# A change to a kernel

A Trainium2 kernel in raw Bass. Each change is traced through the code before it is run; then its result is given, and at the end why.

## The inputs

From the reference program:

~~~python
D_MODEL = 1024
BATCH = 1
SEQ = 1024
DEPTH = 1
MIX_WIDTH = D_MODEL // 2
HG_KEY_DIM = 128
HG_HEADS = MIX_WIDTH // HG_KEY_DIM
HG_VAL_DIM = MIX_WIDTH // HG_HEADS
HG_KEY_WIDTH = HG_HEADS * HG_KEY_DIM
HG_WIDTH = HG_HEADS * HG_VAL_DIM
HG_CHUNK = 64
DIFF_HEAD_DIM = 64
DIFF_HEADS = MIX_WIDTH // (2 * DIFF_HEAD_DIM)
DIFF_QK_WIDTH = DIFF_HEADS * 2 * DIFF_HEAD_DIM
DIFF_V_WIDTH = DIFF_HEADS * 2 * DIFF_HEAD_DIM
Q_BLOCK = 128
IN_WIDTH = 2 * HG_KEY_WIDTH + 2 * HG_WIDTH + 2 * DIFF_QK_WIDTH + 2 * DIFF_V_WIDTH + 2 * D_MODEL
RMS_EPS = 1e-6
kernel_name = "hybrid_hgrn2_diffattn_gated_block"
_drawn_inputs = setup_inputs
def setup_inputs(seed: int = 0) -> dict:
    key = jax.random.key(seed)
    ks = jax.random.split(key, 20)
    f32 = jnp.float32
    n = lambda k, shape, s: jax.random.normal(k, shape, f32) * s
    return {
        "x": n(ks[0], (BATCH, SEQ, D_MODEL), 1.0),
        "c": n(ks[1], (BATCH, D_MODEL), 1.0),
        "w_ada": n(ks[2], (DEPTH, D_MODEL, 3 * D_MODEL), D_MODEL ** -0.5),
        "b_ada": n(ks[3], (DEPTH, 3 * D_MODEL), 0.01),
        "g_pre": 1.0 + n(ks[4], (DEPTH, D_MODEL), 0.02),
        "g_post": 1.0 + n(ks[5], (DEPTH, D_MODEL), 0.02),
        "w_in": n(ks[6], (DEPTH, D_MODEL, IN_WIDTH), D_MODEL ** -0.5),
        "lb_logits": n(ks[7], (DEPTH + 1, HG_KEY_WIDTH), 0.5),
        "hg_norm_gain": 1.0 + n(ks[8], (DEPTH, HG_WIDTH), 0.02),
        "lambda_q1": n(ks[9], (DEPTH, DIFF_HEAD_DIM), 0.1),
        "lambda_k1": n(ks[10], (DEPTH, DIFF_HEAD_DIM), 0.1),
        "lambda_q2": n(ks[11], (DEPTH, DIFF_HEAD_DIM), 0.1),
        "lambda_k2": n(ks[12], (DEPTH, DIFF_HEAD_DIM), 0.1),
        "diff_norm_gain": 1.0 + n(ks[13], (DEPTH, DIFF_V_WIDTH), 0.02),
        "w_branch_a": n(ks[14], (DEPTH, HG_WIDTH, D_MODEL), HG_WIDTH ** -0.5),
        "w_branch_b": n(ks[15], (DEPTH, DIFF_V_WIDTH, D_MODEL), DIFF_V_WIDTH ** -0.5),
        "w_out": n(ks[16], (DEPTH, D_MODEL, D_MODEL), D_MODEL ** -0.5),
    }
def setup_inputs(seed=0):
    import zlib
    import numpy as np
    out = dict(_drawn_inputs(seed))
    spreads = {}
    factors = {'b_ada': 3.826,
     'g_pre': 3.243,
     'g_post': 13.595,
     'hg_norm_gain': 31.342,
     'lambda_q1': 27.691,
     'lambda_k1': 41.558,
     'lambda_k2': 37.352,
     'diff_norm_gain': 38.007,
     'lambda_q2': 8.0}
    for name, (base, spread) in spreads.items():
        noise = np.random.default_rng([zlib.crc32(name.encode()), seed]).standard_normal(out[name].shape)
        drawn = base * np.exp(spread * noise) if base else spread * noise
        out[name] = __import__('jax').numpy.asarray(drawn.astype(out[name].dtype))
    for name, factor in factors.items():
        out[name] = (out[name] * factor).astype(out[name].dtype)
    return out
~~~

## The kernel

This version passes the check below. Parts that the changes do not touch are left out, as marked.

~~~python
from contextlib import ExitStack
import numpy as np
import concourse.bass as bass
from concourse import mybir
ALU = mybir.AluOpType
ACT = mybir.ActivationFunctionType
AX_X = mybir.AxisListType.X
F32 = mybir.dt.float32
F32R = mybir.dt.float32r
I32 = mybir.dt.int32
P = 128
D = 1024
S = 1024
KT = D // P
NT = S // P
HALF = 512
HEADS = 4
MIX = 512
LEVELS = [1, 2, 4, 8, 16, 32, 64]
EPS = 1e-6
LAM_INIT = 0.8 - 0.6 * 1.0
NEG = -1e30
BIG = 2.0 ** 64
DOWN = 2.0 ** -8
UP = 2.0 ** 16
RS = 2.0 ** -12
OVER = P / (RS * 2.0 ** 128)
RS_HALF = 2.0 ** -6
SCRATCH = 1024
BASE = {"q": 0, "f": 512, "i": 1024, "hg": 1536, "dq": 2048, "dk": 2560, "dv": 3072, "dg": 3584,
        "ma": 4096, "mb": 5120}
PAIRS = [("f", "q"), ("i", "hg"), ("dv", "dq"), ("dk", "dg")]
GROUPS = 4 * (HEADS + 2)
PROD = 7
STEPS = GROUPS * PROD
ROUND = 4 * PROD
M1, M2, M6, M5, M7, M3, M4 = range(PROD)
COPIED = (M1, M6, M5, M4)
ADDED = (M2, M7, M3)
def tile_of(g, j):
    r, pair = divmod(g, 4)
    if r < HEADS:
        return PAIRS[pair][j], r
    return ("ma" if r == HEADS else "mb"), 2 * pair + j
def at_product(r, kind_pair, x):
    return PROD * (4 * r + kind_pair) + x
def use(n):
    return n - 6
def slot(v):
    return v % 4 if v < 8 else (v - 8) % 3
def ring_at(v):
    return v - 3 if v < 11 else v - 2
def high_on_act(g):
    return g >= 2
def act_highs(v):
    return v - use(2 * PROD)
def pool_highs(v):
    return v
def act_reads(n):
    return sum((m % PROD) in COPIED for m in range(n + 1))
def dve_reads(n):
    return sum((m % PROD) in ADDED for m in range(2 * PROD, n + 1))
SLOTS = 2 * STEPS
ROUND_SLOTS = 2 * ROUND
ROWS = [7, 6, 5, 4, 3, 2, 1, 0]
QK_AT = [2, 7, 12, 17, 22, 27, 32, 36]
EXP_AT = [4, 9, 14, 19, 24, 29, 34, 37]
COMB_AT = [6, 11, 16, 21, 26, 31, 35, 39]
TR_AT = [(8, 9), (13, 14), (18, 19), (23, 24), (28,), (33,), (37,), (41,)]
PV_AT = [11, 16, 21, 26, 30, 35, 39, 43]
DVT_AT = (0, 3)
SSB_AT = (34, 49)
CLIPB_AT, SQB_AT, OVERB_AT, ROOTB_AT, FINB_AT = (30, 47), (31, 48), (42, 51), (45, 54), (46, 55)
GATEB_AT, MULB_AT = (10, 13), (11, 14)
F_AT = (10, 13)
LEV_AT = [18, 23, 28, 32, 37, 41, 45, 48]
VT_AT, KT_AT, ST_AT, O_AT, SSA_AT = (21, 26), (50, 51), (53, 54), (56, 57), (61, 63)
CLIPA_AT, SQA_AT, OVERA_AT, ROOTA_AT, FINA_AT = (58, 59), (59, 60), (63, 70), (73, 73), (75, 76)
GATEA_AT, MULA_AT = (25, 28), (26, 29)
GATEA_0, MULA_0 = (30, 33), (31, 34)
SUM_HIGH_AT = {16: M6, 20: M5, 24: M7, 28: M4}
SUM_LOW_AT = {17: M6, 21: M5, 26: M7, 30: M4}
EVICT_AT = {19: (2, 0), 23: (2, 1), 27: (3, 0), 29: (3, 1)}
PIECES = [(0, 2), (2, 4), (4, 8)]
def units(m):
    out = []
    for h in range(HEADS):
        s = m - ROUND_SLOTS * (h + 1)
        for name, at in (("dvt", DVT_AT), ("ssb", SSB_AT)):
            out += [(name, h, z) for z in range(2) if s == at[z]]
        for p, i in enumerate(ROWS):
            if s == PV_AT[p]:
                out.append(("pv", h, i))
            if s == QK_AT[p]:
                out.append(("qk", h, i))
            out += [("tr", h, 2 * i + half) for half, at in enumerate(TR_AT[p]) if s == at]
    for h in range(HEADS):
        s = m - ROUND_SLOTS * h
        if s in LEV_AT:
            out.append(("lev", h, LEV_AT.index(s)))
        for name, at in (("vt", VT_AT), ("kt", KT_AT), ("st", ST_AT), ("o", O_AT), ("ssa", SSA_AT)):
            out += [(name, h, z) for z in range(2) if s == at[z]]
    return out
def attention(m, at):
    return [(h, z) for h in range(HEADS) for z in range(len(at)) if m == ROUND_SLOTS * (h + 1) + at[z]]
def recurrence(m, at, first=None):
    return [(h, z) for h in range(HEADS) for z in range(len(at))
            if m == ROUND_SLOTS * h + (first if first and h == 0 else at)[z]]
ORDER = [u for m in range(SLOTS) for u in units(m)]
AT = {u: n for n, u in enumerate(ORDER)}
BANK_Y = {"ssa": "act", "pv": "act", "kt": "act", "o": "act", "lev": "dve", "st": "dve"}
BANK_X = {"tr": "act", "vt": "act", "dvt": "act", "ssb": "act"}
def row_no(h, i):
    return NT * h + NT - 1 - i
def before(u, names):
    return sum(x[0] in names for x in ORDER[:AT[u]])
def y_act(u):
    return before(u, [k for k, e in BANK_Y.items() if e == "act"])
def y_dve(u):
    return before(u, [k for k, e in BANK_Y.items() if e == "dve"])
def x_act(u):
    return before(u, list(BANK_X))
Y_ALL_ACT = sum(BANK_Y.get(u[0]) == "act" for u in ORDER)
Y_ALL_DVE = sum(BANK_Y.get(u[0]) == "dve" for u in ORDER)
X_ALL = sum(u[0] in BANK_X for u in ORDER)
def tr_count(rows):
    h, p = divmod(rows, NT)
    return 12 * h + p + min(p, 4)
def build(nc, x, c, w_ada, b_ada, g_pre, g_post, w_in, lb_logits, hg_norm_gain, lambda_q1, lambda_k1,
          lambda_q2, lambda_k2, diff_norm_gain, w_branch_a, w_branch_b, w_out, out):
    ctx = ExitStack()
    with ctx:
        BLOCK = 4096
        START = SCRATCH + 128
        def block_at(name, at, n=1, dt=F32, shape=None):
            return nc.alloc_sbuf_tensor_at(name, shape or [P, int(n * 1024)], dt, offset=START + int(at * BLOCK))
# ... lines 137 to 139 left out
        ADA_AT = [[8 + kk / 2 for kk in range(KT)], [12 + kk / 2 for kk in range(KT)],
                  [4 + kk for kk in range(KT)]]
        ada = [[block_at(f"ada{p}_{kk}", ADA_AT[p][kk], (b - a) / 4) for kk in range(KT)]
               for p, (a, b) in enumerate(PIECES)]
        acc = block_at("acc", 36, 2)
        sq_x = block_at("sq_x", 38)
        x_in = block_at("x_in", 20, 8)
# ... lines 147 to 178 left out
        Y_AT = [36, 38, 40, 41, 43, 37, 39, 42]
# ... lines 180 to 189 left out
        WO_RAW = [24, 25, 26, 27, 12, 13, 14, 15]
        WO_HI = [0, 1, 2, 3, 4, 5, 6, 7]
# ... lines 192 to 199 left out
        def small(name, n, dt=F32):
            t = nc.alloc_sbuf_tensor_at(name, [P, n], dt, offset=small_at[0])
            small_at[0] += 4 * ((n + 7) // 8 * 8)
            return t
        ident = small("ident", P)
        causal = small("causal", P)
        ones = small("ones", P)
# ... lines 207 to 209 left out
        def col(n):
            used[0] += n
            return cols[:, used[0] - n:used[0]]
        c_col, b_mod, b_gate = col(KT), col(2 * KT), col(KT)
        pre_col, post_col = col(KT), col(KT)
        gain_a, gain_b, lb_raw = col(HEADS), col(HEADS), col(2 * HEADS)
        VECS = used[0]
        vec_cols = cols[:, 0:VECS]
        c_sig, c_silu, gate_col = col(KT), col(KT), col(KT)
# ... lines 219 to 226 left out
        ss_o, r_o, t_o = col(NT), col(NT), col(1)
        assert used[0] <= 256
        o_dram = [nc.dram_tensor(f"o_kept{b}", [HEADS, P, S], F32).ap() for b in "ab"]
        pj = [ctx.enter_context(nc.psum_tensor(f"pj{n}", [P, HALF], F32)) for n in range(2)]
        sp = ctx.enter_context(nc.psum_tensor("sp", [P, 2, 1024], F32))
        bx = ctx.enter_context(nc.psum_tensor("bx", [P, HALF], F32))
        by = ctx.enter_context(nc.psum_tensor("by", [P, HALF], F32))
        def sem(name):
            return ctx.enter_context(nc.semaphore(name))
        s_small = sem("s_small")
        s_vect = sem("s_vect")
        s_vec = sem("s_vec")
        s_lam = sem("s_lam")
        s_xl = [sem(f"s_xl{n}") for n in range(NT)]
        s_ada = [[sem(f"s_ada{p}_{kk}") for kk in range(KT // 2)] for p in range(2)]
        s_const = sem("s_const")
        s_sigc = sem("s_sigc")
# ... lines 244 to 246 left out
        s_rx = sem("s_rx")
        s_rsq = sem("s_rsq")
        s_xna, s_xnb = sem("s_xna"), sem("s_xnb")
        s_xtr = sem("s_xtr")
        s_xt = sem("s_xt")
        s_acc = sem("s_acc")
        s_modp = sem("s_modp")
        s_mod = sem("s_mod")
        s_lb = sem("s_lb")
        s_gain = sem("s_gain")
        s_dv = sem("s_dv")
        s_b, s_bh, s_bl = sem("s_b"), sem("s_bh"), sem("s_bl")
# ... lines 259 to 265 left out
        s_wlo = sem("s_wlo")
        s_first = sem("s_first")
        s_proj = sem("s_proj")
# ... lines 269 to 325 left out
        mod_bank = sp[:, 1, HALF:2 * HALF]
        first_banks = [[by[:, :], bx[:, :]], [pj[0][:, :], pj[1][:, :]],
                       [sp[:, 0, 0:HALF], sp[:, 0, HALF:2 * HALF]], [sp[:, 1, 0:HALF], mod_bank]]
        XT_BANKS = [0, 1, 2, 3, 4, 5, 6, 0, 4, 5, 6, 4, 5, 6, 4, 5]
        xt_bank = [[first_banks[j][th] for th in range(2) for j in range(4)][n] for n in XT_BANKS]
        def part(t, n):
            return t[:, n * HALF:(n + 1) * HALF]
        def home(g, j, half):
            name, n = tile_of(g, j)
            buf = {"f": f, "q": q, "i": stage, "hg": gate_a, "dq": dq, "dk": dk, "dv": stage, "dg": gate_b,
                   "ma": y[n % KT], "mb": sb[n % KT]}[name]
            return part(buf, half)
        def y_free(eng, e):
            eng.wait_ge(s_unit["o"], 2 * HEADS)
            if e == 4:
                eng.wait_ge(s_unit["dvt"], 2 * HEADS)
            elif e == 5:
                eng.wait_ge(s_unit["ssa"], 2 * HEADS)
            elif e in (3, 7):
                eng.wait_ge(s_oah, 2 * HEADS)
        @block.sync
        def _(sp_):
            def load_w(g):
                for m in range(4):
                    j, kh = divmod(m, 2)
                    name, n = tile_of(g, j)
                    base = BASE[name] + P * n
                    sp_.dma_start(w_raw[g % 2][m][:, :].rearrange("p (k n) -> p k n", k=4),
                                  w_in_v[:, 4 * kh:4 * kh + 4, base:base + P]).then_inc(s_wq[g % 2][m], 16)
            def load_wb(m):
                b, mm = divmod(m, KT)
                if m >= 2:
                    sp_.wait_ge(s_wblo, m - 1)
                src = (w_branch_a if b == 0 else w_branch_b)[0].rearrange("(k p) n -> p k n", p=P)
                sp_.dma_start(wb_raw[m % 2][:, :].rearrange("p (k n) -> p k n", k=HEADS),
                              src[:, :, mm * P:(mm + 1) * P]).then_inc(s_wb[m % 2], 16)
            def load_half(g, kh):
                for j in range(2):
                    name, n = tile_of(g, j)
                    base = BASE[name] + P * n
                    sp_.dma_start(w_raw[g][2 * j + kh][:, :].rearrange("p (k n) -> p k n", k=4),
                                  w_in_v[:, 4 * kh:4 * kh + 4, base:base + P]).then_inc(s_wq[g][2 * j + kh], 16)
            w_mod = w_ada[0, :, 0:2 * D].rearrange("k (z f) -> k z f", z=2)
            for half in range(2):
                for t in range(4 * half, 4 * half + 4):
                    sp_.dma_start(x_in[:, t * D:(t + 1) * D], x_v[t * P:(t + 1) * P, :]).then_inc(s_xl[t], 16)
                load_half(half, 0)
            for p, (a, b) in enumerate(PIECES):
                for kk in range(KT):
                    if p == 2 and kk == 0:
                        sp_.wait_ge(s_acc, KT)
                    sp_.dma_start(ada[p][kk][:, :].rearrange("p (z f) -> p z f", z=2),
                                  w_mod[kk * P:(kk + 1) * P, :, a * P:b * P]).then_inc(s_ada[p % 2][kk // 2], 16)
            for half in range(2):
                load_half(half, 1)
            for n, t in enumerate((lambda_q1, lambda_k1, lambda_q2, lambda_k2)):
                sp_.dma_start(lam_in[:, n, :], t.to_broadcast([P, 64])).then_inc(s_lam, 16)
            for g in range(2, GROUPS):
                sp_.wait_ge(s_wlo, 6 if g == 2 else use(PROD * (g - 1)))
                load_w(g)
                if g == 3:
                    sp_.wait_ge(s_bl, 16)
                    sp_.wait_ge(s_t4, 1)
                    sp_.wait_ge(s_t3, 1)
# ... lines 390 to 401 left out
            for b in range(2):
                sp_.wait_ge(s_kept[b], 16 * HEADS)
            sp_.wait_ge(s_wlo, use(PROD * (GROUPS - 1)))
            load_wb(0)
            load_wb(1)
            sp_.wait_ge(s_proj, use(STEPS - PROD + M1) + 1)
            for h in range(HEADS):
                sp_.dma_start(o_raw[0][h][:, :], o_dram[0][h]).then_inc(s_or[0], 16)
            sp_.wait_ge(s_proj, use(STEPS - PROD + M5) + 1)
            for h in range(HEADS):
                sp_.dma_start(o_raw[1][h][:, :], o_dram[1][h]).then_inc(s_or[1], 16)
            sp_.wait_ge(s_proj, use(STEPS - 1) + 1)
            for kk in range(4):
                sp_.dma_start(wo_raw[kk][:, :], w_out[0, kk * P:(kk + 1) * P, :]).then_inc(s_wo[kk], 16)
# ... lines 416 to 434 left out
        N_IDENT = 10 + 1
        N_CONST = 10 + 2 + 6 + 6
        @block.gpsimd
        def _(pool):
            def select(view, pattern, base, mult, fill, op=ALU.is_ge):
                pool.affine_select(out=view, in_=view, compare_op=op, fill=fill, base=base,
                                   pattern=pattern, channel_multiplier=mult).then_inc(s_const, 1)
                done[0] += 1
# ... lines 443 to 455 left out
            def combine(dst, a, b, op):
                if sums[0]:
                    pool.wait_ge(s_wsum, sums[0])
                pool.tensor_tensor(dst[:, :], a[:, :], b[:, :], op).then_inc(s_wsum, 1)
                sums[0] += 1
                pool.wait_ge(s_wsum, sums[0])
            def ring_free(v):
                if v >= 4:
                    pool.wait_ge(s_proj, ring_at(v))
            def high(v, raw):
                pool.tensor_copy(w_hi[slot(v)][:, :], raw[:, :]).then_inc(s_whi, 1)
            def low(v, g, raw):
                if high_on_act(g):
                    pool.wait_ge(s_whj, act_highs(v) + 1)
                else:
                    pool.wait_ge(s_whi, pool_highs(v) + 1)
                pool.tensor_tensor(w_lo[slot(v)][:, :], raw[:, :], w_hi[slot(v)][:, :].bitcast(F32),
                                   ALU.subtract).then_inc(s_wlo, 1)
            def split(v, g, raw):
                if not high_on_act(g):
                    high(v, raw)
                low(v, g, raw)
            def first_sum(g):
                for e in (0, 2):
                    pool.wait_ge(s_wq[g % 2][e], 16 * (g // 2 + 1))
                combine(w_raw[g % 2][2], w_raw[g % 2][0], w_raw[g % 2][2], ALU.subtract)
# ... lines 482 to 519 left out
            def wb_low(m):
                z = m % 2
                pool.wait_ge(s_wb[z], 16 * (m // 2 + 1))
                if m >= 2:
                    pool.wait_ge(s_unit["br"], 2 * (m - 1))
                else:
                    pool.wait_ge(s_kept[0], 16 * HEADS)
                pool.tensor_copy(wb_hi[z][:, :], wb_raw[z][:, :]).then_inc(s_wbhi, 1)
                pool.wait_ge(s_wbhi, m + 1)
                pool.tensor_tensor(wb_lo[z][:, :], wb_raw[z][:, :], wb_hi[z][:, :].bitcast(F32),
                                   ALU.subtract).then_inc(s_wblo, 1)
            def wo_low(kk):
                pool.wait_ge(s_wohi, kk + 1)
                pool.tensor_tensor(wo_lo[kk][:, :], wo_raw[kk][:, :], wo_hi[kk][:, :].bitcast(F32),
                                   ALU.subtract).then_inc(s_wolo, 1)
# ... lines 535 to 541 left out
        def _(pe):
            def unit(u):
# ... lines 544 to 632 left out
                last.then_inc(s_unit[name], 1)
            pe.wait_ge(s_const, N_IDENT)
            pe.wait_ge(s_small, 7 * 16)
            pe.transpose(mod_bank[:, 0:VECS], vec_rows[0:VECS, :], ident[0:VECS, 0:VECS]).then_inc(s_vect, 1)
            def x_block(n):
                half, kk = divmod(n, KT)
                if n == 0:
                    pe.wait_ge(s_xna, 4)
                elif n == KT:
                    pe.wait_ge(s_xnb, 4)
                if n == 7:
                    pe.wait_ge(s_xt, 1)
                elif n >= 8:
                    pe.wait_ge(s_xt, n - 3 if n < 11 else n - 2)
                for t in range(4):
                    last = pe.transpose(xt_bank[n][:, t * P:(t + 1) * P],
                                        x_in[:, (4 * half + t) * D + kk * P:(4 * half + t) * D + (kk + 1) * P], ident[:, :])
                last.then_inc(s_xtr, 1)
            def mod_columns(p):
                a, b = PIECES[p]
                pe.wait_ge(s_acc, KT * (p + 1))
                if p:
                    pe.wait_ge(s_mod, p)
                for z in range(2):
                    for e in range(a, b):
                        c0 = 2 * P * a + z * P * (b - a) + P * (e - a)
                        last = pe.matmul(mod_bank[:, KT * z + e:KT * z + e + 1], acc[:, c0:c0 + P], ones[:, 0:1],
                                         start=True, stop=True)
                last.then_inc(s_modp, 1)
            def first_product(j, kh, th, kk):
                ks = slice(kk * P, (kk + 1) * P)
                v = 4 * kh + j
                bank, wh, wl = first_banks[j][th], w_hi[slot(v)][:, ks], w_lo[slot(v)][:, ks]
                m = ((M1, M7), (M2, M3))[kh][th]
                first, last = kh == 0 and kk == 0, kh == 1 and kk == 3
                pe.matmul(bank, wh, part(b_hi[m], kk), start=first, stop=False, skip_group_check=True)
                pe.matmul(bank, wh, part(b_lo[m], kk), start=False, stop=False, skip_group_check=True)
                return pe.matmul(bank, wl, part(b_hi[m], kk), start=False, stop=last, skip_group_check=True)
            for n in range(KT):
                x_block(n)
            pe.wait_ge(s_const, N_CONST)
            pe.wait_ge(s_vec, 1)
            mod_columns(0)
            pe.wait_ge(s_xt, KT)
            for _ in range(2):
                pe.matmul(first_banks[3][0], ident[:, :], sc[:, 0:HALF], start=True, stop=True)
            for kk in range(4):
                pe.wait_ge(s_bl, kk + 1)
                for j in range(4):
                    if kk == 0:
                        pe.wait_ge(s_wlo, j + 1)
                    first_product(j, 0, 0, kk)
                if kk == 0:
                    mod_columns(1)
                elif kk < 3:
                    for n in range(4):
                        x_block(KT + 4 * (kk - 1) + n)
            mod_columns(2)
            pe.wait_ge(s_xt, 2 * KT)
            for j in range(4):
                if j == 3:
                    pe.wait_ge(s_mod, len(PIECES))
                for kk in range(4):
                    if j == 0:
                        pe.wait_ge(s_bl, 4 + kk + 1)
                    last = first_product(j, 0, 1, kk)
                last.then_inc(s_proj, 1)
            for j, th in ((0, 0), (1, 0), (0, 1), (1, 1)):
                pe.wait_ge(s_wlo, 5 + j)
                for kk in range(4):
                    if j == 0:
                        pe.wait_ge(s_bl, 8 + 4 * th + kk + 1)
                    last = first_product(j, 1, th, kk)
                last.then_inc(s_proj if th else s_first, 1)
            for n in range(16):
                if n < PROD * 2:
                    for u in units(2 * PROD + n):
                        unit(u)
                j, th, kk = 2 + n // 8, n // 4 % 2, n % 4
                if n % 8 == 0:
                    pe.wait_ge(s_wlo, 5 + j)
                last = first_product(j, 1, th, kk)
                if kk == 3:
                    last.then_inc(s_proj if th else s_first, 1)
            def product(n, half):
                g, m = divmod(n, PROD)
                v = use(n)
                if half == 0:
# ... lines 721 to 724 left out
                    else:
                        pe.wait_ge(s_pjd, dve_reads(n - 2))
                    pe.wait_ge(s_wlo, v + 1)
                    if g == 2 and m in (M6, M5, M7, M4):
                        pe.wait_ge(s_blo[m], 1)
# ... lines 730 to 736 left out
                if half == 1:
                    last.then_inc(s_proj, 1)
            for m in range(4 * PROD, SLOTS):
                if m == 53:
# ... lines 741 to 794 left out
        def _(act):
# ... lines 796 to 800 left out
            def square(t):
                act.wait_ge(s_xl[t], 16)
                if t:
                    act.wait_ge(s_ssx, t)
                act.activation(sq_x[:, :], x_in[:, t * D:(t + 1) * D], ACT.Square,
                               accum_out=ss_x[:, t:t + 1]).then_inc(s_ssx, 1)
            def root(half):
                act.wait_ge(s_rx, half + 1)
                r = r_x[:, 4 * half:4 * half + 4]
                act.activation(r, r, ACT.Sqrt, scale=RS_HALF * RS_HALF).then_inc(s_rsq, 1)
            def scale_x(t):
                x_t = x_in[:, t * D:(t + 1) * D]
                act.activation(x_t, x_t, ACT.Copy, scale=r_x[:, t:t + 1]).then_inc(s_xnb, 1)
            def x_out(n):
                half, kk = divmod(n, KT)
                act.wait_ge(s_xtr, n + 1)
                act.activation(part(xq[kk // 4][half], kk % 4), xt_bank[n], ACT.Copy).then_inc(s_xt, 1)
            HI_OF = ((M1, M7), (M2, M3))
            def affine(e):
                kh, th, kk = e // 8, e // 4 % 2, e % 4
                t = part(xq[kh][th], kk)
                act.wait_ge(s_xt, KT * th + 4 * kh + kk + 1)
                act.activation(t, t, ACT.Identity, scale=mod_s[:, 4 * kh + kk:4 * kh + kk + 1],
                               bias=mod_b[:, 4 * kh + kk:4 * kh + kk + 1]).then_inc(s_b, 1)
            def block_high(e):
                kh, th, kk = e // 8, e // 4 % 2, e % 4
                act.wait_ge(s_b, e + 1)
                act.activation(part(b_hi[HI_OF[kh][th]], kk), part(xq[kh][th], kk), ACT.Copy).then_inc(s_bh, 1)
            def blocks(e0, e1):
                affine(e0)
                for e in range(e0 + 1, e1):
                    affine(e)
                    block_high(e - 1)
                block_high(e1 - 1)
            square(0)
            square(1)
            act.wait_ge(s_vec, 1)
            act.activation(c_sig, c_col, ACT.Sigmoid).then_inc(s_sigc, 1)
            act.wait_ge(s_lb, 1)
            act.activation(lb, lb_diff, ACT.Sigmoid).then_inc(s_sigc, 1)
            act.activation(one_less_lb, lb_diff, ACT.Sigmoid, scale=-1.0).then_inc(s_sigc, 1)
            square(2)
            square(3)
            root(0)
            for t in range(4, NT):
                square(t)
            root(1)
            act.wait_ge(s_rsq, 2)
            for n in range(4):
                x_out(n)
            scale_x(4)
            x_out(4)
            x_out(5)
            scale_x(5)
            x_out(6)
            x_out(7)
            act.wait_ge(s_mod, 1)
            blocks(0, 2)
            scale_x(6)
            scale_x(7)
            act.wait_ge(s_mod, 2)
            blocks(2, 4)
            for n in range(KT, KT + 4):
                x_out(n)
            blocks(4, 5)
            for n in range(KT + 4, 2 * KT):
                x_out(n)
            blocks(5, 8)
            act.wait_ge(s_mod, 3)
            blocks(8, 16)
            def first_out(j, th):
                if th:
                    act.wait_ge(s_proj, 5 + j)
                else:
                    act.wait_ge(s_first, j + 1)
                act.activation(part((f, q, stage, gate_a)[j], th), first_banks[j][th], ACT.Copy).then_inc(s_pja, 1)
            def sum_high(m, raw):
                act.activation(b_hi[m][:, :], raw[:, :], ACT.Copy).then_inc(s_bhi[m], 1)
            def event(n):
                g, m = divmod(n, PROD)
                r = g // 4
                if m not in COPIED:
                    return
                act.wait_ge(s_proj, use(n) + 1)
                bank = pj[n % 2]
                if m == M1:
# ... lines 887 to 917 left out
            def gate_sig(gate, half):
                if gates[0]:
                    act.wait_ge(s_gm, gates[0])
                act.activation(sig[:, :], part(gate, half), ACT.Sigmoid).then_inc(s_gs, 1)
                gates[0] += 1
# ... lines 923 to 942 left out
            def merge_gate(g, m, j, half):
                if m == M4:
                    act.wait_ge(s_pja, act_reads(PROD * g + m))
                else:
                    act.wait_ge(s_pjd, dve_reads(PROD * g + m))
                act.activation(home(g, j, half), home(g, j, half), ACT.Sigmoid).then_inc(s_ms, 1)
# ... lines 949 to 1014 left out
            def o_high(b):
                act.wait_ge(s_or[b], 16 * HEADS)
                act.wait_ge(s_proj, use(STEPS - PROD + (M2 if b == 0 else M7)) + 1)
                for h in range(HEADS):
                    act.activation(o_hi[b][:, h * S:(h + 1) * S], o_raw[b][h][:, :], ACT.Copy).then_inc(s_ohi[b], 1)
# ... lines 1020 to 1093 left out
            def wo_high(kk):
                act.wait_ge(s_wo[kk], 16)
                if kk == 4:
                    act.wait_ge(s_unit["br"], 16)
                act.activation(wo_hi[kk][:, :], wo_raw[kk][:, :], ACT.Copy).then_inc(s_wohi, 1)
# ... lines 1099 to 1113 left out
            for t in range(NT):
# ... lines 1115 to 1118 left out
                act.wait_ge(s_ro, t + 1)
                act.activation(r_o[:, t:t + 1], r_o[:, t:t + 1], ACT.Sqrt).then_inc(s_rsqo, 1)
        @block.vector
        def _(dve):
            seq = [0]
            def then(ins):
                seq[0] += 1
                ins.then_inc(s_dv, 1)
                dve.wait_ge(s_dv, seq[0])
            dve.wait_ge(s_vect, 1)
            dve.tensor_copy(vec_cols, mod_bank[:, 0:VECS]).then_inc(s_vec, 1)
            dve.wait_ge(s_vec, 1)
            dve.tensor_tensor(lb_diff, lb_raw[:, 0:HEADS], lb_raw[:, HEADS:2 * HEADS], ALU.subtract).then_inc(s_lb, 1)
            dve.wait_ge(s_sigc, 1)
            then(dve.tensor_tensor(c_silu, c_col, c_sig, ALU.mult))
            dve.tensor_scalar(gain_a, gain_a, RS_HALF, None, ALU.mult)
            dve.tensor_scalar(gain_b, gain_b, (1.0 - LAM_INIT) * RS_HALF, None, ALU.mult).then_inc(s_gain, 1)
            def norm(half):
                dve.wait_ge(s_ssx, 4 * half + 4)
                ts = slice(4 * half, 4 * half + 4)
                then(dve.tensor_scalar(ss_x[:, ts], ss_x[:, ts], RS / D, EPS * RS, ALU.mult, ALU.add))
                dve.reciprocal(r_x[:, ts], ss_x[:, ts]).then_inc(s_rx, 1)
            def scale_x(t):
                x_t = x_in[:, t * D:(t + 1) * D]
                dve.tensor_scalar(x_t, x_t, r_x[:, t:t + 1], None, ALU.mult).then_inc(s_xna, 1)
            def add_ada(p, kk):
                a, b = PIECES[p]
                part_acc = acc[:, 2 * P * a:2 * P * b]
                if kk % 2 == 0:
                    dve.wait_ge(s_ada[p % 2][kk // 2], 64 if p == 2 else 32)
                if kk == 0:
                    dve.tensor_scalar(part_acc, ada[p][kk][:, :], c_silu[:, 0:1], None, ALU.mult).then_inc(s_acc, 1)
                else:
                    dve.wait_ge(s_acc, KT * p + kk)
                    dve.scalar_tensor_tensor(out=part_acc, in0=ada[p][kk][:, :], scalar=c_silu[:, kk:kk + 1], in1=part_acc,
                                             op0=ALU.mult, op1=ALU.add).then_inc(s_acc, 1)
            def mod_piece(p):
                a, b = PIECES[p]
                dve.wait_ge(s_modp, p + 1)
                psum = mod_bank[:, 0:2 * KT].rearrange("p (z e) -> p z e", z=2)
                then(dve.tensor_tensor(mod_both[:, :, a:b], psum[:, :, a:b], b_both[:, :, a:b], ALU.add))
                dve.scalar_tensor_tensor(out=mod_s[:, a:b], in0=mod_1[:, a:b], scalar=1.0, in1=pre_col[:, a:b], op0=ALU.add,
                                         op1=ALU.mult).then_inc(s_mod, 1)
            LO_OF = ((M1, M7), (M2, M3))
            def block_low(e):
                kh, th, kk = e // 8, e // 4 % 2, e % 4
                m = LO_OF[kh][th]
                dve.wait_ge(s_bh, e + 1)
                dve.tensor_tensor(part(b_lo[m], kk), part(xq[kh][th], kk), part(b_hi[m], kk).bitcast(F32),
                                  ALU.subtract).then_inc(s_bl, 1)
            norm(0)
            dve.wait_ge(s_rsq, 1)
            for t in range(4):
                scale_x(t)
            norm(1)
            for kk in range(KT):
                add_ada(0, kk)
            add_ada(1, 0)
            add_ada(1, 1)
            mod_piece(0)
            add_ada(1, 2)
            add_ada(1, 3)
            block_low(0)
            add_ada(1, 4)
            add_ada(1, 5)
            block_low(1)
            add_ada(1, 6)
            add_ada(1, 7)
            add_ada(2, 0)
            mod_piece(1)
            add_ada(2, 1)
            block_low(2)
            add_ada(2, 2)
            block_low(3)
            add_ada(2, 3)
            add_ada(2, 4)
            add_ada(2, 5)
            block_low(4)
            add_ada(2, 6)
            add_ada(2, 7)
            mod_piece(2)
            for e in range(5, 8):
                block_low(e)
            for kk in range(4):
                dve.tensor_tensor(part(b_raw[M5], kk), part(xq[0][1], kk), part(xq[0][0], kk), ALU.subtract).then_inc(s_t1, 1)
                block_low(8 + kk)
# ... lines 1205 to 1210 left out
            dve.tensor_tensor(b_raw[M4][:, :], xq[1][0][:, :], b_raw[M6][:, :], ALU.subtract).then_inc(s_t4, 1)
            dve.wait_ge(s_proj, 4)
            dve.tensor_tensor(b_raw[M7][:, :], xq[1][1][:, :], xq[0][1][:, :], ALU.subtract).then_inc(s_t3, 1)
            def sum_low(m, raw):
                dve.wait_ge(s_bhi[m], 1)
                dve.tensor_tensor(b_lo[m][:, :], raw[:, :], b_hi[m][:, :].bitcast(F32), ALU.subtract).then_inc(s_blo[m], 1)
            dve.wait_ge(s_gain, 1)
            dve.wait_ge(s_sigc, 3)
            dve.wait_ge(s_const, N_CONST)
            def event(n):
                g, m = divmod(n, PROD)
# ... lines 1222 to 1257 left out
            def gate_mul(gate, half):
                gates[0] += 1
                dve.wait_ge(s_gs, gates[0])
                dve.tensor_tensor(part(gate, half), part(gate, half), sig[:, :], ALU.mult).then_inc(s_gm, 1)
            fs = {1: f[:, :], 2: f2[:, :], 4: f[:, 0:256], 8: f[:, 256:384], 16: f[:, 384:448], 32: f[:, 448:480],
                  64: f64_, 128: f128_}
            def update(g):
                pairs = fs[g].rearrange("p (b s) -> p b s", s=2)
                qv = q[:, :].rearrange("p (b s j) -> p b s j", s=2, j=g)[:, :, 1, :]
                kv = k[:, :].rearrange("p (b s j) -> p b s j", s=2, j=g)[:, :, 0, :]
                shape = [P, 512 // g, g]
                dve.tensor_tensor(qv, qv, pairs[:, :, 0:1].to_broadcast(shape), ALU.mult)
                dve.tensor_tensor(kv, kv, pairs[:, :, 1:2].to_broadcast(shape), ALU.mult).then_inc(s_upd, 1)
# ... lines 1271 to 1330 left out
            def clip_a(h, n):
                dve.wait_ge(s_ya, y_act(("o", h, n)) + 1)
                dve.tensor_scalar(part(k, n), part(oa, n), BIG, -BIG, ALU.min, ALU.max).then_inc(s_clipa, 1)
            def clip_b(h, e):
                dve.wait_ge(s_ya, y_act(("pv", h, 0 if e else 4)) + 1)
                dve.wait_ge(s_gm, gates[0])
                if h or e:
                    dve.wait_ge(s_obh, 2 * h + e)
                dve.tensor_scalar(sig[:, :], part(ob, 1 - e), BIG, -BIG, ALU.min, ALU.max).then_inc(s_clipb, 1)
            def over(buf, done):
                then(dve.reciprocal(buf, buf))
                dve.scalar_tensor_tensor(out=buf, in0=buf, scalar=OVER, in1=buf, op0=ALU.is_gt, op1=ALU.mult).then_inc(done, 1)
            def combine(h, i):
                w, pair = (i + 1) * P, 2 * (i % 2)
                dve.wait_ge(s_exp, 2 * row_no(h, i) + 2)
                then(dve.reciprocal(rden[:, 0:2], den[:, pair:pair + 2]))
                then(dve.tensor_scalar(p1[:, 0:w], p1[:, 0:w], rden[:, 1:2], neg_lam, ALU.mult, ALU.mult))
                dve.scalar_tensor_tensor(out=p0[i % 2][:, 0:w], in0=p0[i % 2][:, 0:w], scalar=rden[:, 0:1], in1=p1[:, 0:w],
                                         op0=ALU.mult, op1=ALU.add).then_inc(s_comb, 1)
            def finish(o, root, gain, gate, done):
                then(dve.tensor_tensor(o, o, root, ALU.mult))
                dve.scalar_tensor_tensor(out=o, in0=o, scalar=gain, in1=gate, op0=ALU.mult, op1=ALU.mult).then_inc(done, 1)
            def o_low(b):
                for h in range(HEADS):
                    dve.wait_ge(s_ohi[b], h + 1)
                    if h == 0:
                        dve.wait_ge(s_proj, use(STEPS - PROD + (M6 if b == 0 else M3)) + 1)
                    cut = slice(h * S, (h + 1) * S)
                    dve.tensor_tensor(o_lo[b][:, cut], o_raw[b][h][:, :], o_hi[b][:, cut].bitcast(F32),
                                      ALU.subtract).then_inc(s_olo[b], 1)
# ... lines 1361 to 1418 left out
            def y_low(m):
                dve.wait_ge(s_yhi, m + 1)
                dve.tensor_tensor(y_lo[m][:, :], y[m][:, :], y_hi[m][:, :].bitcast(F32),
                                  ALU.subtract).then_inc(s_ylo, 1)
# ... lines 1423 to 1453 left out
_INS = ["x", "c", "w_ada", "b_ada", "g_pre", "g_post", "w_in", "lb_logits", "hg_norm_gain", "lambda_q1", "lambda_k1",
        "lambda_q2", "lambda_k2", "diff_norm_gain", "w_branch_a", "w_branch_b", "w_out"]
def kernel(**inputs):
# ... lines 1457 to 1460 left out
    for name in _INS:
        a = np.ascontiguousarray(inputs[name])
        arrays[f"in_{name}"] = a
        args.append(nc.dram_tensor(f"in_{name}", a.shape, mybir.dt.from_np(a.dtype), kind="ExternalInput").ap())
    out = nc.dram_tensor("out_x", inputs["x"].shape, F32, kind="ExternalOutput").ap()
# ... lines 1466 to 1469 left out
~~~

## The check

Each version is built for the chip and then run in the instruction-level simulator with its race detector on. The run must end, and the outputs must be finite and agree with the reference within bounds. A version can fail by a data race, a semaphore race, a deadlock, NaN or inf, wrong values, a read of memory that it has not written, or a refusal by the build. The simulator fills memory that was never written with NaN and refuses most reads of bytes that still belong to an earlier tile.

## Change 1, to the kernel above

~~~diff
--- before.py
+++ after.py
@@ -82,6 +82,8 @@
 SUM_LOW_AT = {17: M6, 21: M5, 26: M7, 30: M4}
 EVICT_AT = {19: (2, 0), 23: (2, 1), 27: (3, 0), 29: (3, 1)}
 PIECES = [(0, 2), (2, 4), (4, 8)]
+DIRECT = [[4, 5, 6, 7], [0, 1, 2, 3]]
+ADDS = [4, 8, 16]
 def units(m):
     out = []
     for h in range(HEADS):
@@ -326,7 +328,8 @@
         mod_bank = sp[:, 1, HALF:2 * HALF]
         first_banks = [[by[:, :], bx[:, :]], [pj[0][:, :], pj[1][:, :]],
                        [sp[:, 0, 0:HALF], sp[:, 0, HALF:2 * HALF]], [sp[:, 1, 0:HALF], mod_bank]]
-        XT_BANKS = [0, 1, 2, 3, 4, 5, 6, 0, 4, 5, 6, 4, 5, 6, 4, 5]
+        mod_banks = [mod_bank, first_banks[0][1], mod_bank]
+        XT_BANKS = [0, 1, 2, 3, 4, 5, 6, 0, 6, 4, 5, 6, 6, 6, 6, 6]
         xt_bank = [[first_banks[j][th] for th in range(2) for j in range(4)][n] for n in XT_BANKS]
         def part(t, n):
             return t[:, n * HALF:(n + 1) * HALF]
@@ -366,16 +369,22 @@
                     sp_.dma_start(w_raw[g][2 * j + kh][:, :].rearrange("p (k n) -> p k n", k=4),
                                   w_in_v[:, 4 * kh:4 * kh + 4, base:base + P]).then_inc(s_wq[g][2 * j + kh], 16)
             w_mod = w_ada[0, :, 0:2 * D].rearrange("k (z f) -> k z f", z=2)
-            for half in range(2):
+            def load_x(half):
                 for t in range(4 * half, 4 * half + 4):
                     sp_.dma_start(x_in[:, t * D:(t + 1) * D], x_v[t * P:(t + 1) * P, :]).then_inc(s_xl[t], 16)
-                load_half(half, 0)
-            for p, (a, b) in enumerate(PIECES):
+            def load_piece(p):
+                a, b = PIECES[p]
                 for kk in range(KT):
-                    if p == 2 and kk == 0:
-                        sp_.wait_ge(s_acc, KT)
                     sp_.dma_start(ada[p][kk][:, :].rearrange("p (z f) -> p z f", z=2),
                                   w_mod[kk * P:(kk + 1) * P, :, a * P:b * P]).then_inc(s_ada[p % 2][kk // 2], 16)
+            load_x(0)
+            load_half(0, 0)
+            load_piece(0)
+            load_half(1, 0)
+            load_piece(1)
+            load_x(1)
+            sp_.wait_ge(s_modp, 1)
+            load_piece(2)
             for half in range(2):
                 load_half(half, 1)
             for n, t in enumerate((lambda_q1, lambda_k1, lambda_q2, lambda_k2)):
@@ -636,28 +645,40 @@
             pe.transpose(mod_bank[:, 0:VECS], vec_rows[0:VECS, :], ident[0:VECS, 0:VECS]).then_inc(s_vect, 1)
             def x_block(n):
                 half, kk = divmod(n, KT)
-                if n == 0:
-                    pe.wait_ge(s_xna, 4)
-                elif n == KT:
-                    pe.wait_ge(s_xnb, 4)
+                if n == KT + 1:
+                    pe.wait_ge(s_mod, 2)
+                if n == KT:
+                    pe.wait_ge(s_xna, 6)
+                    pe.wait_ge(s_xnb, 2)
                 if n == 7:
                     pe.wait_ge(s_xt, 1)
-                elif n >= 8:
-                    pe.wait_ge(s_xt, n - 3 if n < 11 else n - 2)
+                elif n == 11:
+                    pe.wait_ge(s_xt, 9)
+                elif n >= 12:
+                    pe.wait_ge(s_xt, n)
                 for t in range(4):
                     last = pe.transpose(xt_bank[n][:, t * P:(t + 1) * P],
                                         x_in[:, (4 * half + t) * D + kk * P:(4 * half + t) * D + (kk + 1) * P], ident[:, :])
                 last.then_inc(s_xtr, 1)
+            def mod_direct(p, kk):
+                a, b = PIECES[p]
+                pe.wait_ge(s_ada[p][kk // 2], 32)
+                for z in range(2):
+                    for e in range(a, b):
+                        c0 = z * P * (b - a) + P * (e - a)
+                        last = pe.matmul(mod_banks[p][:, KT * z + e:KT * z + e + 1], ada[p][kk][:, c0:c0 + P], c_silu[:, kk:kk + 1],
+                                         start=(kk == DIRECT[p][0] and z == 0 and e == a), stop=False, skip_group_check=True)
+                return last
             def mod_columns(p):
                 a, b = PIECES[p]
-                pe.wait_ge(s_acc, KT * (p + 1))
-                if p:
+                pe.wait_ge(s_acc, ADDS[p])
+                if p == 2:
                     pe.wait_ge(s_mod, p)
                 for z in range(2):
                     for e in range(a, b):
                         c0 = 2 * P * a + z * P * (b - a) + P * (e - a)
-                        last = pe.matmul(mod_bank[:, KT * z + e:KT * z + e + 1], acc[:, c0:c0 + P], ones[:, 0:1],
-                                         start=True, stop=True)
+                        last = pe.matmul(mod_banks[p][:, KT * z + e:KT * z + e + 1], acc[:, c0:c0 + P], ones[:, 0:1],
+                                         start=(p == 2), stop=True, skip_group_check=True)
                 last.then_inc(s_modp, 1)
             def first_product(j, kh, th, kk):
                 ks = slice(kk * P, (kk + 1) * P)
@@ -668,14 +689,29 @@
                 pe.matmul(bank, wh, part(b_hi[m], kk), start=first, stop=False, skip_group_check=True)
                 pe.matmul(bank, wh, part(b_lo[m], kk), start=False, stop=False, skip_group_check=True)
                 return pe.matmul(bank, wl, part(b_hi[m], kk), start=False, stop=last, skip_group_check=True)
-            for n in range(KT):
-                x_block(n)
-            pe.wait_ge(s_const, N_CONST)
-            pe.wait_ge(s_vec, 1)
-            mod_columns(0)
-            pe.wait_ge(s_xt, KT)
             for _ in range(2):
                 pe.matmul(first_banks[3][0], ident[:, :], sc[:, 0:HALF], start=True, stop=True)
+            for t in range(4):
+                if t == 3:
+                    pe.wait_ge(s_xnb, 1)
+                else:
+                    pe.wait_ge(s_xna, t + 1)
+                for n in range(KT - 1):
+                    last = pe.transpose(xt_bank[n][:, t * P:(t + 1) * P], x_in[:, t * D + n * P:t * D + (n + 1) * P], ident[:, :])
+                    if t == 3:
+                        last.then_inc(s_xtr, 1)
+                if t == 1:
+                    pe.wait_ge(s_gain, 1)
+                if t >= 1:
+                    mod_direct(0, DIRECT[0][t - 1])
+            mod_direct(0, DIRECT[0][3])
+            mod_columns(0)
+            x_block(KT - 1)
+            pe.wait_ge(s_const, N_CONST)
+            pe.wait_ge(s_xt, 5)
+            for kk in DIRECT[1]:
+                mod_direct(1, kk)
+            pe.wait_ge(s_xt, KT)
             for kk in range(4):
                 pe.wait_ge(s_bl, kk + 1)
                 for j in range(4):
@@ -684,26 +720,34 @@
                     first_product(j, 0, 0, kk)
                 if kk == 0:
                     mod_columns(1)
-                elif kk < 3:
-                    for n in range(4):
-                        x_block(KT + 4 * (kk - 1) + n)
-            mod_columns(2)
+            for n in range(4):
+                x_block(KT + n)
+            pe.wait_ge(s_xt, KT + 3)
+            for kk in range(4):
+                pe.wait_ge(s_bl, 4 + kk + 1)
+                for j in range(2):
+                    last = first_product(j, 0, 1, kk)
+                    if kk == 3:
+                        last.then_inc(s_proj, 1)
+                x_block(KT + 4 + kk)
+                if kk == 1:
+                    mod_columns(2)
             pe.wait_ge(s_xt, 2 * KT)
-            for j in range(4):
+            for j in range(2, 4):
                 if j == 3:
                     pe.wait_ge(s_mod, len(PIECES))
                 for kk in range(4):
-                    if j == 0:
-                        pe.wait_ge(s_bl, 4 + kk + 1)
                     last = first_product(j, 0, 1, kk)
                 last.then_inc(s_proj, 1)
-            for j, th in ((0, 0), (1, 0), (0, 1), (1, 1)):
-                pe.wait_ge(s_wlo, 5 + j)
+            for th in range(2):
                 for kk in range(4):
-                    if j == 0:
-                        pe.wait_ge(s_bl, 8 + 4 * th + kk + 1)
-                    last = first_product(j, 1, th, kk)
-                last.then_inc(s_proj if th else s_first, 1)
+                    pe.wait_ge(s_bl, 8 + 4 * th + kk + 1)
+                    for j in range(2):
+                        if kk == 0 and th == 0:
+                            pe.wait_ge(s_wlo, 5 + j)
+                        last = first_product(j, 1, th, kk)
+                        if kk == 3:
+                            last.then_inc(s_proj if th else s_first, 1)
             for n in range(16):
                 if n < PROD * 2:
                     for u in units(2 * PROD + n):
@@ -832,40 +876,45 @@
                     affine(e)
                     block_high(e - 1)
                 block_high(e1 - 1)
-            square(0)
-            square(1)
+            act.wait_ge(s_const, 3)
+            act.activation(t_o, ones[:, 0:1], ACT.Sqrt)
+            for t in range(4):
+                square(t)
+            root(0)
             act.wait_ge(s_vec, 1)
             act.activation(c_sig, c_col, ACT.Sigmoid).then_inc(s_sigc, 1)
             act.wait_ge(s_lb, 1)
             act.activation(lb, lb_diff, ACT.Sigmoid).then_inc(s_sigc, 1)
             act.activation(one_less_lb, lb_diff, ACT.Sigmoid, scale=-1.0).then_inc(s_sigc, 1)
-            square(2)
-            square(3)
-            root(0)
-            for t in range(4, NT):
+            act.wait_ge(s_rsq, 1)
+            scale_x(3)
+            act.activation(t_o, ones[:, 0:1], ACT.Sqrt)
+            for n in range(KT):
+                x_out(n)
+            act.wait_ge(s_mod, 1)
+            blocks(0, 1)
+            blocks(1, 2)
+            square(4)
+            square(5)
+            act.wait_ge(s_mod, 2)
+            blocks(2, 4)
+            for t in range(6, NT):
                 square(t)
             root(1)
             act.wait_ge(s_rsq, 2)
-            for n in range(4):
+            scale_x(7)
+            x_out(KT)
+            blocks(4, 5)
+            for n in range(KT + 1, KT + 3):
                 x_out(n)
-            scale_x(4)
-            x_out(4)
-            x_out(5)
-            scale_x(5)
-            x_out(6)
-            x_out(7)
-            act.wait_ge(s_mod, 1)
-            blocks(0, 2)
-            scale_x(6)
-            scale_x(7)
-            act.wait_ge(s_mod, 2)
-            blocks(2, 4)
-            for n in range(KT, KT + 4):
-                x_out(n)
-            blocks(4, 5)
-            for n in range(KT + 4, 2 * KT):
-                x_out(n)
-            blocks(5, 8)
+            blocks(5, 6)
+            x_out(KT + 3)
+            x_out(KT + 4)
+            blocks(6, 7)
+            x_out(KT + 5)
+            blocks(7, 8)
+            x_out(KT + 6)
+            x_out(KT + 7)
             act.wait_ge(s_mod, 3)
             blocks(8, 16)
             def first_out(j, th):
@@ -1129,10 +1178,6 @@
             dve.tensor_copy(vec_cols, mod_bank[:, 0:VECS]).then_inc(s_vec, 1)
             dve.wait_ge(s_vec, 1)
             dve.tensor_tensor(lb_diff, lb_raw[:, 0:HEADS], lb_raw[:, HEADS:2 * HEADS], ALU.subtract).then_inc(s_lb, 1)
-            dve.wait_ge(s_sigc, 1)
-            then(dve.tensor_tensor(c_silu, c_col, c_sig, ALU.mult))
-            dve.tensor_scalar(gain_a, gain_a, RS_HALF, None, ALU.mult)
-            dve.tensor_scalar(gain_b, gain_b, (1.0 - LAM_INIT) * RS_HALF, None, ALU.mult).then_inc(s_gain, 1)
             def norm(half):
                 dve.wait_ge(s_ssx, 4 * half + 4)
                 ts = slice(4 * half, 4 * half + 4)
@@ -1146,16 +1191,16 @@
                 part_acc = acc[:, 2 * P * a:2 * P * b]
                 if kk % 2 == 0:
                     dve.wait_ge(s_ada[p % 2][kk // 2], 64 if p == 2 else 32)
-                if kk == 0:
-                    dve.tensor_scalar(part_acc, ada[p][kk][:, :], c_silu[:, 0:1], None, ALU.mult).then_inc(s_acc, 1)
+                if kk == (0, KT // 2, 0)[p]:
+                    dve.tensor_scalar(part_acc, ada[p][kk][:, :], c_silu[:, kk:kk + 1], None, ALU.mult).then_inc(s_acc, 1)
                 else:
-                    dve.wait_ge(s_acc, KT * p + kk)
+                    dve.wait_ge(s_acc, ADDS[p] - (KT // 2, KT, KT)[p] + kk)
                     dve.scalar_tensor_tensor(out=part_acc, in0=ada[p][kk][:, :], scalar=c_silu[:, kk:kk + 1], in1=part_acc,
                                              op0=ALU.mult, op1=ALU.add).then_inc(s_acc, 1)
             def mod_piece(p):
                 a, b = PIECES[p]
                 dve.wait_ge(s_modp, p + 1)
-                psum = mod_bank[:, 0:2 * KT].rearrange("p (z e) -> p z e", z=2)
+                psum = mod_banks[p][:, 0:2 * KT].rearrange("p (z e) -> p z e", z=2)
                 then(dve.tensor_tensor(mod_both[:, :, a:b], psum[:, :, a:b], b_both[:, :, a:b], ALU.add))
                 dve.scalar_tensor_tensor(out=mod_s[:, a:b], in0=mod_1[:, a:b], scalar=1.0, in1=pre_col[:, a:b], op0=ALU.add,
                                          op1=ALU.mult).then_inc(s_mod, 1)
@@ -1168,37 +1213,42 @@
                                   ALU.subtract).then_inc(s_bl, 1)
             norm(0)
             dve.wait_ge(s_rsq, 1)
-            for t in range(4):
-                scale_x(t)
-            norm(1)
-            for kk in range(KT):
+            scale_x(0)
+            scale_x(1)
+            dve.wait_ge(s_sigc, 1)
+            then(dve.tensor_tensor(c_silu, c_col, c_sig, ALU.mult))
+            dve.tensor_scalar(gain_a, gain_a, RS_HALF, None, ALU.mult)
+            dve.tensor_scalar(gain_b, gain_b, (1.0 - LAM_INIT) * RS_HALF, None, ALU.mult).then_inc(s_gain, 1)
+            scale_x(2)
+            for kk in range(4):
                 add_ada(0, kk)
-            add_ada(1, 0)
-            add_ada(1, 1)
             mod_piece(0)
-            add_ada(1, 2)
-            add_ada(1, 3)
+            add_ada(1, 4)
             block_low(0)
-            add_ada(1, 4)
             add_ada(1, 5)
             block_low(1)
             add_ada(1, 6)
             add_ada(1, 7)
+            mod_piece(1)
+            block_low(2)
+            block_low(3)
             add_ada(2, 0)
-            mod_piece(1)
             add_ada(2, 1)
-            block_low(2)
-            add_ada(2, 2)
-            block_low(3)
-            add_ada(2, 3)
+            norm(1)
+            dve.wait_ge(s_rsq, 2)
+            for t in range(4, 7):
+                scale_x(t)
+            for kk in range(2, 4):
+                add_ada(2, kk)
+            block_low(4)
             add_ada(2, 4)
             add_ada(2, 5)
-            block_low(4)
+            block_low(5)
             add_ada(2, 6)
             add_ada(2, 7)
+            block_low(6)
+            block_low(7)
             mod_piece(2)
-            for e in range(5, 8):
-                block_low(e)
             for kk in range(4):
                 dve.tensor_tensor(part(b_raw[M5], kk), part(xq[0][1], kk), part(xq[0][0], kk), ALU.subtract).then_inc(s_t1, 1)
                 block_low(8 + kk)
~~~

### Trace

1. The hunks in order.
 - Constants: adds `DIRECT` and `ADDS`.
 - Banks: `mod_banks = [mod_bank, bx, mod_bank]`; `XT_BANKS` entries 8 to 15 become 6,4,5,6,6,6,6,6.
 - Sync queue: order becomes x 0-3, w half 0, piece 0, w half 1, piece 1, x 4-7, `s_modp` >= 1, piece 2.
 - PE: `x_block` waits, new `mod_direct`, `mod_columns` with mixed `start`, transposes looped by t, later blocks interleaved with products.
 - ACT: dummy Sqrt into `t_o`, squares and roots moved, `scale_x(3)` and `scale_x(7)` here.
 - DVE: `c_silu` moved later, fewer `add_ada`, new order.

2. Bank map. `xt_bank` flattens th outer, j inner: 0=by, 1=pj0, 2=sp00, 3=sp10, 4=bx, 5=pj1, 6=sp01, 7=`mod_bank`. Blocks 0 to 6 use 0 to 6, block 7 uses by. Piece 0 accumulates in `mod_bank`, piece 1 in bx, piece 2 in `mod_bank`.

3. Does the vector transpose survive until DVE reads it? PE transposes into `mod_bank` (`s_vect`); DVE copies it (`s_vec`). The two warm-up matmuls write `first_banks[3][0]`, sp10, reading `sc`, whose content at that time depends on earlier writers. They moved from after `s_xt` >= 8 and `s_const` >= N_CONST to directly after the vector transpose, where only `s_const` >= N_IDENT and `s_small` are waited.

4. Is `sc` written by then? The operand is `sc[:, 0:HALF]`, allocated in left-out lines. `s_const` counts up to N_CONST = 10+2+6+6 = 24, against N_IDENT = 11. The count `10 + 1` covers ten earlier pool operations plus the identity select; which of the ten fills which buffer is not printed. Before the change the wait was N_CONST, so a memset of `sc` could lie among the first ten or in the later 13. ACT's new wait `s_const` >= 3 for `ones` shows that early memsets come before the selects. The form 10 memsets + identity, then causal and 12 others, fits `sc` memset among the ten, but this is not printed. It remains open. The result in sp10 is overwritten: block 3 transposes into it later on the same PE queue, in order.

5. PE first loop. t=0 waits `s_xna` >= 1; t=1 `s_xna` >= 2; t=2 >= 3; t=3 `s_xnb` >= 1. DVE issues `scale_x(0)`, `scale_x(1)`, then `scale_x(2)`: three `s_xna` increments. ACT's `scale_x(3)` is the first `s_xnb`. At t=3 blocks 0 to 6 each raise `s_xtr`, giving 1..7; block 7 gives 8. Order matches `x_out(0..7)`, whose waits are n+1.

6. `mod_direct(0, ...)`: after t=1 PE waits `s_gain` >= 1, which follows DVE's `c_silu` under `then`. `c_silu` waits `s_sigc` 1, from ACT after `root(0)`. DVE's `scale_x(0)`, `scale_x(1)` precede it with `s_rsq` >= 1; no cycle. ACT's `scale_x(3)` follows the three sigmoids; the second waits `s_lb`, raised before `norm`. `s_vec` is waited by ACT only, and PE's write into `mod_bank` must follow DVE's read of it: `s_gain` is raised by DVE after `s_vec`, so it covers that read. The old `pe.wait_ge(s_vec, 1)` vanished and is covered.

7. Accumulation in `mod_bank`. `start` is set for kk=4, z=0, e=0 only; that clears all bits of bank x four quadrants (M=128). The other columns overwrite with bits clear, kk=5,6,7 add, and `mod_columns(0)` adds the `acc` sum with `start=(p == 2)` False. Per the Trainium skill's PSUM page a matmul without `first_mm` overwrites where the bit is clear and adds where set. Columns are disjoint: z*8+e for e 0,1. Contraction: `ada[p][kk]` [K, M] stationary against `c_silu` column kk, moving N=1; dtype F32 both. It gives sum over rows k of w*c, the same as `acc` through `ones`. Correct: kk 0-3 on DVE, 4-7 on PE.

8. `ones` and `acc`. `mod_columns(0)` waits `s_acc` >= 4: `ADDS[0]`=4 and DVE's four `add_ada(0, 0..3)`. The wait on N_CONST now follows; `ones` was waited by `s_const`>=11 if among the ten, and ACT's >= 3 points that way. DVE waits: p=0: 4-4+kk = kk for kk 1..3. p=1: 8-8+kk: 5 to 7, counts 5,6,7. p=2: 16-8+kk = 9..15. All consistent. DVE's start kk for p=1 is 4.

9. Semaphores `s_ada[p % 2][kk // 2]`. Piece 2 reuses index 0 at 64. Piece 0's readers: DVE waits 32 on kk 0, 2; PE waits 32 on kk 4..7 (indices 2, 3). Piece 2 DMA issues after `s_modp` >= 1, raised after PE's `mod_columns(0)`. That is after PE's waits and, through `s_acc` >= 4, after DVE's. Thus no increment of piece 2 can meet the 32 waits. Index 2 and 3 of p=0 at piece 0: DVE waits 64 for piece 2, and 32 from piece 0 is ordered? DVE at `add_ada(2, 0)` follows `mod_piece(0)`, so it is.

10. Piece 2 memory. `ADA_AT[2]` is 4+kk, blocks 4 to 11, of size (8-4)/4=1 block; piece 0 is 8 to 12, piece 1 12 to 16. Among the pieces it overlaps only with piece 0, freed by `s_modp` 1: PE in-order completion covers `mod_direct(0)`, DVE reads via `s_acc`. Blocks 8-11 had the same tenant rule before, with the wait at `s_acc` >= 8.

11. x tiles 4-7 load late; `s_xl` per tile. Sharing: `x_in` blocks 20 to 28 exclusively at that point. `sq_x` chained by `s_ssx`.

12. Bank bx. Block 4 goes into bx; ACT's `x_out(4)` raises `s_xt` 5; PE waits `s_xt` >= 5 before `mod_direct(1)`. `x_out(7)` needs `s_xtr` 8, done before. Start on kk=0 clears bx. Columns z*8+e, e 2,3. kk 0..3 on PE, 4..7 on DVE. `mod_columns(1)` waits `s_acc` >= 8 and adds. It sits after kk=0 products, which wait `s_bl` >= 1 and `s_wlo`. DVE: `mod_piece(0)`, `add_ada(1,4)`, `block_low(0)`, then 5, `block_low(1)`, 6, 7: `block_low(1)` needs ACT `blocks(1,2)` after `s_mod` 1. Only `s_mod` 1 needed, no cycle.

13. `s_mod` coverage: affine kk 0,1 use columns 0,1 (piece 0), blocks 2,3 piece 1, later piece 2. ACT `square(4)`, `square(5)` lie between; they need x 4, 5, queued after piece 1 and without a wait. `blocks(0,1)` and `blocks(1,2)` are fine.

14. bx reuse: block 9 uses bank 4=bx. `x_block(9)` waits `s_mod` >= 2, after DVE `mod_piece(1)` read bx. Block 8 uses sp01, read by `x_out(6)`, ensured by `s_xt` >= 8. Block 10 uses pj1, freed by `x_out(5)`. Block 11 uses sp01, waits `s_xt` >= 9. Blocks 12 to 15 use sp01, wait `s_xt` >= n: block 12 needs `x_out(11)`, the 12th; correct.

15. By the time of `first_product(0,0,1)` bx must be free of block 9 and pj1 (j=1) of block 10: `s_xt` >= 11 precedes. sp01 (j=2) waits `s_xt` >= 16, `mod_bank` (j=3) waits `s_mod` >= 3. Good. by is read by `x_out(7)`, covered by `s_xt` >= 8 before the kk loop.

16. Deadlock over that interleave. PE after block 11: `s_bl` >= 5, products, block 12 (`s_xt` >= 12), `s_bl` >= 6, block 13, `mod_columns(2)`, `s_bl` >= 7, block 14, `s_bl` >= 8, block 15. ACT: `x_out(8)`, `blocks(4,5)` (needs `s_xt` 9), 9, 10, `blocks(5,6)`, `x_out(11)`, `x_out(12)`, `blocks(6,7)`, 13, `blocks(7,8)`, 14, 15. `x_out(12)` needs block 12, needing `s_bl` 5 and `s_xt` 12: both earlier. `x_out(13)` needs block 13, needing `s_bl` 6. `x_out(14)` needs `s_bl` 7, `mod_columns(2)`. `x_out(15)` needs `s_bl` 8, from `blocks(7,8)`. DVE reaches 7 through adds that need only DMA. `mod_columns(2)` needs `s_acc` 16, before `block_low(6)`. No cycle.

17. `s_xna`/`s_xnb` for half 2: DVE tiles 4-6 give `s_xna` 6; ACT tile 7 gives `s_xnb` 2. DVE's `norm(1)` needs `s_ssx` 8: ACT squares after `s_mod` 2, set by `mod_piece(1)` earlier. `root(1)` follows. Blocks' `s_b`, `s_bh` counts run 1 to 16 in order.

18. `mod_bank` for piece 2: `start=True`, waits `s_mod` 2; DVE's `mod_piece(0)` read is earlier. `s_proj` sequence: j 0,1 then 2,3 give 1 to 4; then `s_first` 1, 2 and `s_proj` 5, 6 in j order, matching `first_out`. `s_wlo` 5+j is waited at kk 0 for each j.

19. ACT's `t_o` writes: two dummy Sqrts into the same column, read by nobody before the tail; between them ACT waits on `s_ssx`, raised by squares issued after the first, which covers it. `t_o`'s other user is in left-out lines. Input `ones` waits `s_const` >= 3, consistent with `ones` being an early memset, whose order is not printed.

20. Forecast: no fault in the printed lines. The riskiest new access is the early `sc` read, whose writer is unseen, followed by the reuse of bx for piece 1, closed by `s_xt` >= 5 and `s_mod` >= 2. A pass is expected.

Verdict before the run: it passes the check (chance of passing: 77 in 100).

### Result

The version passed the check. It also gave the right result on a Trainium2 chip.

## Why change 1 passed

A near version failed with a data race:

~~~text
RaceCondition: Single-core race (core 0)
READ(cols_234) without proper synchronization with prior op WRITE(cols_234) which is Activation instruction #13, but this READ is only synchronized with Activation instructions through #12.
Prior Instruction I-6741 : ACT Activation wait:S[s_rx]>=1 out=[dt.float32@cols_234_set+132:[[256, 128], [1, 4]]] in=[dt.float32@cols_234_set+132:[[256, 128], [1, 4]], 0, 0.000244140625, 0] func=ActivationFunctionType.Sqrt  update:S[s_rsq]++1
[cut]
~~~

From that version to this one (the hunks that bear on the fault; 6 others are left out):

~~~diff
--- before.py
+++ after.py
@@ -883,4 +887,5 @@
             act.activation(lb, lb_diff, ACT.Sigmoid).then_inc(s_sigc, 1)
             act.activation(one_less_lb, lb_diff, ACT.Sigmoid, scale=-1.0).then_inc(s_sigc, 1)
+            act.wait_ge(s_rsq, 1)
             scale_x(3)
             act.activation(t_o, ones[:, 0:1], ACT.Sqrt)
~~~

The easiest break is a new same-engine read after write on ACT. The change gives tile 3 to ACT: `scale_x(3)` uses `scale=r_x[:, t:t + 1]`, and `root(0)`, also on ACT, writes `r_x` columns 0 to 3 and raises `s_rsq`. Queue order alone does not make that write complete, so `act.wait_ge(s_rsq, 1)` stands directly before `scale_x(3)`.

The near version lacks that line. Its message names the write: I-6741, a Sqrt waiting `S[s_rx]>=1`, scale 0.000244140625 = 2^-12 = `RS_HALF * RS_HALF`, over four columns, raising `s_rsq`. That is `root(0)`, Activation #13, while the read is ordered only through #12. The reader is cut off; likely it is `scale_x(3)`, because DVE's printed readers wait on `s_rsq`. In the kernel before, ACT scaled only tiles 4 to 7, after `act.wait_ge(s_rsq, 2)`, and DVE scaled tile 3 after `s_rsq` 1.

The rule comes from the message. The Trainium skill's VectorE page agrees that a same-engine read-after-write needs a semaphore, and reports stale scale operands on ScalarE for consecutive instructions. In the passing version three Sigmoids stand between, and the hunk shows two of them in the near version, so harm on a chip from the near version is not run and unclear.

The trace in hindsight. The forecast was right, but no step closed the deciding risk: step 5 uses `scale_x(3)` only for its `s_xnb` count, and the `s_rsq` wait before it is never quoted. Steps 5, 7, 12 and 14 to 18 close the bank reuse and most counts.

Step 6, "`s_vec` is waited by ACT only": DVE also has `dve.wait_ge(s_vec, 1)`. Step 13, "later piece 2": that begins with block 8, because blocks 4 to 7 use columns 0 to 3 again, of pieces 0 and 1. Step 16, "adds that need only DMA": that path also waits `s_modp`, `s_bh`, `s_ssx` and `s_rsq`. Step 17, "ACT squares after `s_mod` 2": squares 4 and 5 precede that wait; 6 and 7 follow it.

Steps 4, 8, 11 and 19 rest partly on left-out lines. The pass settles, for the check, the early `sc` and `ones` reads.

To carry over. When a change moves work onto the engine that also produces its scale operand, check that a wait on this engine or an explicit drain covers the producer's write before the read, even though both stand in one queue.
